# A change to a kernel

A Trainium2 kernel in Tile. Each change is traced through the code before it is run; then its result is given, and at the end why.

## The inputs

From the reference program:

~~~python
D_MODEL = 1024
BATCH = 1
SEQ = 512
DEPTH = 1
LN_EPS = 1e-5
RMS_EPS = 1e-6
GLA_HEADS = 4
GLA_DK = D_MODEL // 2
GLA_DV = D_MODEL
GLA_HK = GLA_DK // GLA_HEADS
GLA_HV = GLA_DV // GLA_HEADS
GLA_GATE_RANK = 16
GLA_TAU = 16.0
GLA_CHUNK = 64
MLA_HEADS = 8
MLA_Q_RANK = 384
MLA_KV_RANK = 256
MLA_NOPE = 128
MLA_ROPE = 64
MLA_V = 128
MLA_QK = MLA_NOPE + MLA_ROPE
ROPE_THETA = 10000.0
Q_BLOCK = 128
D_FF = 4 * D_MODEL
N_BRANCH = 2
DEEPNORM_ALPHA = (2.0 * DEPTH) ** 0.25
DEEPNORM_BETA = (8.0 * DEPTH) ** -0.25
IN_SPLITS = (GLA_DK, GLA_DK, GLA_DV, GLA_DV, GLA_GATE_RANK, MLA_Q_RANK, MLA_KV_RANK + MLA_ROPE, N_BRANCH * D_MODEL)
D_IN = sum(IN_SPLITS)
kernel_name = 'hybrid_gla_mla_deepnorm_block'
~~~

The reference program's inputs, by name, type and shape:

~~~text
x: float32 [1, 512, 1024]
positions: int32 [1, 512]
ln_in_g: float32 [1024]
ln_in_b: float32 [1024]
w_in: float32 [1, 1024, 5840]
w_gla_a2: float32 [1, 16, 512]
b_gla_a2: float32 [1, 512]
gla_norm_g: float32 [1, 1024]
w_o_gla: float32 [1, 1024, 1024]
q_a_norm_g: float32 [1, 384]
w_q_b: float32 [1, 384, 1536]
kv_a_norm_g: float32 [1, 256]
w_kv_b: float32 [1, 256, 2048]
w_o_mla: float32 [1, 1024, 1024]
b_gate: float32 [1, 2048]
w_out: float32 [1, 1024, 1024]
ln1_g: float32 [1, 1024]
ln1_b: float32 [1, 1024]
w_ff1: float32 [1, 1024, 4096]
w_ff2: float32 [1, 4096, 1024]
ln2_g: float32 [1, 1024]
ln2_b: float32 [1, 1024]
~~~

## The kernel

This version passes the check below. Parts that the changes do not touch are left out, as marked.

~~~python
import math
from contextlib import ExitStack
import numpy as np
import concourse.bass as bass
import concourse.tile as tile
from concourse import mybir
from concourse._compat import with_exitstack
F32 = mybir.dt.float32
F32R = mybir.dt.float32r
BF = mybir.dt.bfloat16
I32 = mybir.dt.int32
U8 = mybir.dt.uint8
AF = mybir.ActivationFunctionType
ALU = mybir.AluOpType
AX = mybir.AxisListType
P = 128
T = 512
D = 1024
NT = T // P
NK = D // P
LN_EPS = 1e-5
RMS_EPS = 1e-6
GH = 4
HV = 256
MH = 8
QR = 384
KVR = 256
NOPE = 128
ROPE = 64
HQ = NOPE + ROPE
DFF = 4 * D
ALPHA = 2.0 ** 0.25
C_Q, C_K, C_V, C_R, C_A, C_G = 0, 512, 1024, 2048, 3072, 3792
LAT = 720
LQ = 16
LKV = 400
LKR = 656
MAGIC = 12582912.0
# ... lines 39 to 41 left out
PI_F = float(np.nextafter(np.float32(math.pi), np.float32(0.0)))
LEVELS = (1, 2, 4, 8, 16, 32, 64)
PACK_A = P + 2 * NK
PACK_B = 3 + 2 + NK + GH + 2 * NK + 2 * NK + P + 32
@with_exitstack
def tile_hybrid_block(ctx: ExitStack, tc: tile.TileContext, I, out, dbg=None):
    nc = tc.nc
    dbg = dbg or {}
    consts = ctx.enter_context(tc.tile_pool(name="consts", bufs=1))
    pa = ctx.enter_context(tc.tile_pool(name="pa", bufs=32))
    pb = ctx.enter_context(tc.tile_pool(name="pb", bufs=22))
    sm = ctx.enter_context(tc.tile_pool(name="sm", bufs=4))
    pm = ctx.enter_context(tc.tile_pool(name="pm", bufs=4, space=bass.MemoryType.PSUM))
    px = ctx.enter_context(tc.tile_pool(name="px", bufs=4, space=bass.MemoryType.PSUM))
    pd = ctx.enter_context(tc.tile_pool(name="pd", bufs=1, space=bass.MemoryType.DRAM))
    uid = [0]
    def nm(s):
        uid[0] += 1
        return f"{s}_{uid[0]}"
    TAG_C = ('h0', 'qn', 'PT1', 'res', 'bc', 'T1', 'T2')
    TAG_W = {'wraw': 3, 'whi': 2, 'wlo': 2}
    def A(shape, dt=F32, n="a"):
        tag, bufs = ("C", 8) if n in TAG_C else (n, TAG_W[n]) if n in TAG_W else ("A", 24)
        return pa.tile(shape, dt, tag=tag, bufs=bufs, name=nm(n))
    def B(shape, dt=F32, n="b"):
        return pb.tile(shape, dt, tag="B", name=nm(n))
    def S(shape, dt=F32, n="s"):
        return sm.tile(shape, dt, tag=n, name=nm(n))
    def DR(shape, n):
        n = nm(n)
        return pd.tile(shape, F32, tag=n, name=n)
    def MM(n="mm"):
        return pm.tile([P, T], F32, tag="mm", name=nm(n))
    def PX(shape=(P, T), dt=F32, n="px"):
        return px.tile(list(shape), dt, tag="px", name=nm(n))
    def f(ap):
        return ap.bitcast(F32)
    act = nc.scalar.activation
    vtt = nc.vector.tensor_tensor
    vts = nc.vector.tensor_scalar
    stt = nc.vector.scalar_tensor_tensor
    gtt = nc.gpsimd.tensor_tensor
    mm = nc.tensor.matmul
    def bcast_row(name):
        t = A([P, D], F32, "bc")
        src = I[name]
        nc.scalar.dma_start(t, bass.AP(tensor=src.tensor, offset=src.offset, ap=[[0, P], [1, D]]))
        return t
    def split(src, hi, lo, scale=None):
        if scale is None:
            act(hi, src, AF.Copy)
            return vtt(lo, src, f(hi), op=ALU.subtract)
        else:
            act(hi, src, AF.Copy, scale=scale)
            return stt(lo, src, scale, f(hi), op0=ALU.mult, op1=ALU.subtract)
    ca = consts.tile([P, PACK_A], F32, name="ca")
    nc.scalar.dma_start(ca, I["c_pack_a"])
    xt = []
    def load_x(*tts):
        for tt in tts:
            t = A([P, D], F32, "x")
            for c in (slice(0, T), slice(T, D)) if tt == 0 else (slice(0, D),):
                nc.sync.dma_start(t[:, c], I["x"][tt * P:(tt + 1) * P, c])
            xt.append(t)
# ... lines 106 to 109 left out
    mhalf = consts.tile([P, 8], F32, name="mhalf")
    nc.vector.memset(mhalf, -0.5)
    identr = consts.tile([P, P], F32R, name="identr")
    identb = consts.tile([P, P], BF, name="identb")
    negb = consts.tile([P, P], BF, name="negb")
    stream = []
    st = {"dma": 0, "spl": 0, "gates": ()}
    DMA_AHEAD, SPLIT_AHEAD = 2, 1
    def plan(name, c0, n, k_lo=0, k_hi=None, heads=None, res=False, per=2):
        w = I[name]
        K = w.shape[0] // P
        k_hi = K if k_hi is None else k_hi
        idx = []
        for k0 in range(k_lo, k_hi, per):
            nk = min(per, k_hi - k0)
            if heads is None:
                src = w.rearrange("(k p) n -> p k n", p=P)
                dmas = [(slice(0, nk), src[:, k0:k0 + nk, c0:c0 + n], None)]
            else:
                hw, h0, nh = heads
                src = w.rearrange("(k p) (h c) -> p k h c", p=P, c=hw)
                cw = n // nh
                dmas = [(kk, src[:, k0 + kk, h0:h0 + nh, c0:c0 + cw], cw) for kk in range(nk)]
            idx.append(len(stream))
            stream.append({"dmas": dmas, "nk": nk, "n": n, "res": res})
        return {"idx": idx, "nk": k_hi - k_lo, "per": per}
# ... lines 136 to 165 left out
    def weights(pl, k):
        per = pl["per"]
        i = pl["idx"][k // per]
        pump(i)
        hi, lo = stream[i]["w"]
        return hi[:, k % per, :], lo[:, k % per, :]
    active = []
    def spawn(g):
        active.append(g)
        return g
    def step(g):
        try:
            next(g)
        except StopIteration:
            active.remove(g)
    WID = [2]
    def tick(width):
        for g in list(active[:width or WID[0]]):
            step(g)
    def finish(*gs):
        while any(g in active for g in gs):
            for g in list(active):
                if g in gs:
                    step(g)
    def part(x, i, c):
        return x[i][:, c] if isinstance(x, tuple) else x[:, i, c]
    def gemm_fm(pl, xs, n, evac, width=None, toks=slice(0, T), accs=None, guard=None):
        na = n // P
        accs = accs or [MM() for _ in range(na)]
        for k in range(pl["nk"]):
            hi, lo = weights(pl, k)
            xh, xl = part(xs[k], 0, toks), part(xs[k], 1, toks)
            first, last = k == 0, k == pl["nk"] - 1
            for a in range(na):
                c = slice(a * P, (a + 1) * P)
                o = accs[a][:, toks]
                mm(o, hi[:, c], xh, start=first, stop=False)
                mm(o, hi[:, c], xl, start=False, stop=False)
                mm(o, lo[:, c], xh, start=False, stop=last)
            if not last:
                tick(width)
        if guard:
            guard()
        if evac is not None:
            for a in range(na):
                evac(a, accs[a])
                if a == na // 2 - 1:
                    pump(pl["idx"][-1] + 1)
        tick(width)
        return accs
    def gemm_tm(pls, xs, n, evac, width=None, tts=range(NT), guard=None, ks=None, accs=None, new=None, fine=False):
        accs = {} if accs is None else accs
        share = n <= 256 and len(pls) == 1 and len(tts) == NT
        nk = pls[0]["nk"]
        for k in ks or range(nk):
            ws = [weights(pl, k) for pl in pls]
            first, last = k == 0, k == nk - 1
            for tt in tts:
                c = slice(tt * P, (tt + 1) * P)
                xh, xl = xs[k][:, 0, c], xs[k][:, 1, c]
                for j, (hi, lo) in enumerate(ws):
                    if first:
                        if share and tt % 2:
                            accs[tt, j] = accs[tt - 1, j][:, 256:]
                        else:
                            accs[tt, j] = (new or MM)()
                    o = accs[tt, j][:, :n]
                    opens = first and not (share and tt % 2)
# ... lines 234 to 242 left out
        if guard:
            guard()
        todo = [(tt, j) for tt in tts for j in range(len(pls))]
        for i, (tt, j) in enumerate(todo):
            evac(tt, j, accs[tt, j])
            if i == len(todo) // 2 - 1:
                pump(pls[-1]["idx"][-1] + 1)
        tick(width)
    HOMES = "wwrawarawawawa"
    half = LAT // 2
    PL = {}
    for i in range(2):
        PL["lat", i] = plan("w_in", C_A + i * half, half, res=True)
    PL["q"] = plan("w_in", C_Q, T)
    PL["k"] = plan("w_in", C_K, T)
    for hp in range(2):
        PL["v", hp] = plan("w_in", C_V + hp * T, T)
        PL["r", hp] = plan("w_in", C_R + hp * T, T)
    def plan_qr(g):
        PL["qr", g] = plan("w_q_b", NOPE, 4 * ROPE, heads=(HQ, 4 * g, 4))
    for mb in range(2):
        PL["g", 0, mb] = plan("w_in", C_G + mb * T, T)
    WQ = {}
    HOME = {"w": ("whi", "wlo"), "r": ("wraw", "wraw"), "a": ("xh", "xl")}
    FMO = (("11", 0), ("21", 1), ("t1", 2), ("22", 5), ("t2", 3), ("t3", 6), ("t4", 4))
    UNITS = {"g1": ("w_in", C_G + D), "yg": ("w_o_gla", 0)}
    def plan_src(key, seq, homes):
        PL[key] = []
        for n, op in enumerate(seq):
            PL[key].append(len(stream))
            stream.append({"src": lambda q=(key, op): WQ[q], "nk": 2, "n": T, "res": False, "ahead": 2,
                           "home": homes[n % len(homes)]})
    def u_src(key, i, j, hf):
        name, c0 = UNITS[key]
        src = I[name].rearrange("(k p) n -> p k n", p=P)
        return src[:, 4 * hf + i:4 * hf + i + 3:2, c0 + j * T:c0 + (j + 1) * T]
    def u_sum(key, a, to, hf, x):
        t = WQ[key, (to, hf)] = WQ[key, (a, hf)]
        vtt(t, t, x, op=ALU.add)
    for key in UNITS:
        PL[key] = []
        for op, _ in FMO:
            for hf in range(2):
                PL[key].append(len(stream))
                e = {"nk": 2, "n": T, "res": False}
                if op[0] != "t":
                    e["dmas"] = [(slice(0, 2), u_src(key, int(op[0]) - 1, int(op[1]) - 1, hf), None)]
                else:
                    e["src"] = lambda q=(key, (op, hf)): WQ[q]
                if op == "22":
                    e["post"] = lambda raw, q=(key, "t1", "t2", hf): u_sum(*q, raw)
                elif op == "t2":
                    e["post"] = lambda raw, q=(key, "t2", "t4", hf): u_sum(*q, WQ[q[0], ("21", q[3])])
                stream.append(e)
        if key == "g1":
            for br in range(2):
                plan_qr(br)
    def plan_pair(pr):
        PL["qn", pr] = plan("w_q_b", 0, 2 * P, heads=(HQ, 2 * pr, 2))
        PL["kn", pr] = plan("w_kv_b", 0, 2 * P, heads=(2 * P, 2 * pr, 2))
        PL["mv", pr] = plan("w_kv_b", P, 2 * P, heads=(2 * P, 2 * pr, 2))
    plan_pair(0)
    plan_pair(1)
    plan_pair(2)
    plan_pair(3)
    for mb in range(2):
        PL["ym", mb] = plan("w_o_mla", mb * T, T)
    def plan_zip(key, specs):
        pls = [{"idx": [], "nk": 8, "per": 2} for _ in specs]
        for k0 in range(0, 8, 2):
            for j, (name, c0, kb, res) in enumerate(specs):
                pls[j]["idx"] += plan(name, c0, T, kb + k0, kb + k0 + 2, res=res)["idx"]
        PL[key] = pls
    plan_zip("out", [("w_out", 0, 0, True), ("w_out", T, 0, True)])
    FC = 4
    F1 = [((0, 4), (4, 2), (6, 2))] + [tuple((b, 2) for b in range(0, 8, 2))] * 2 + [((0, 4), (4, 4))]
    WIN = (("11", 0, 0), ("21", 0, 1), ("11", 1, 0), ("21", 1, 1), ("T1", 0, 2), ("T1", 1, 2), ("T2", 0, 3), ("T2", 1, 3),
           ("T4", 0, 4), ("T4", 1, 4), ("22", 0, 5), ("22", 1, 5), ("T3", 0, 6), ("T3", 1, 6))
    fb = 0
    for ci in range(FC):
        nb = 8
        for b, w in F1[ci]:
            PL["f1", ci, b] = plan("w_ff1", (fb + b) * P, w * P, res=(ci == 0 and b == 0), per=8 // w)
        if ci < FC - 1:
            plan_src(("f2", ci), [(op, hf) for op, hf, _ in WIN], HOMES)
        else:
            plan_zip("f2last", [("w_ff2", 0, fb, True), ("w_ff2", T, fb, True)])
        fb += nb
    def ln_rows(src, dst, mv, on_act=False):
        bst = S([P, 2, 6], F32, "bst")
        for j in range(2):
            nc.vector.bn_stats(bst[:, j, :], src[:, j * T:(j + 1) * T])
        nc.vector.bn_aggr(mv, bst)
        vts(mv[:, 1:2], mv[:, 1:2], LN_EPS, None, op0=ALU.add)
        gtt(mv[:, 1:2], mv[:, 1:2], mhalf[:, 0:1], op=ALU.pow)
        if on_act:
            nmr = S([P, 1], F32, "nmr")
            stt(nmr, mv[:, 0:1], -1.0, mv[:, 1:2], op0=ALU.mult, op1=ALU.mult)
            act(dst, src, AF.Identity, scale=mv[:, 1:2], bias=nmr)
        else:
            vts(dst, src, mv[:, 0:1], mv[:, 1:2], op0=ALU.subtract, op1=ALU.mult)
    def ln_transpose(rows, g, b, outs, hf, alt=False, n="h0"):
        tk = slice(hf * 256, (hf + 1) * 256)
        for k in range(NK):
            if len(outs) <= k:
                outs.append(A([P, 2, T], F32R, n) if n == "h0" else (B([P, T], F32R, n), B([P, T], F32R, n)))
            p = MM() if alt and k in (4, 5) else PX()
            for i in range(2):
                nc.tensor.transpose(p[:, i * P:(i + 1) * P], rows[2 * hf + i][:, k * P:(k + 1) * P], ident)
            tmp = B([P, 256], F32, "lnt")
            hi, lo = part(outs[k], 0, tk), part(outs[k], 1, tk)
            ha = act(hi, p[:, :256], AF.Identity, scale=g[:, k:k + 1], bias=b[:, k:k + 1])
            if alt and k % 2:
                act(tmp, p[:, :256], AF.Identity, scale=g[:, k:k + 1], bias=b[:, k:k + 1])
            else:
                vts(tmp, p[:, :256], g[:, k:k + 1], b[:, k:k + 1], op0=ALU.mult, op1=ALU.add)
            hd = vtt(lo, tmp, f(hi), op=ALU.subtract)
            if n == "h1":
                st["ln"] = (ha, hd)
            else:
                if len(rawd) <= k:
                    rawd.append(DR([P, T], "hrawd"))
                nc.gpsimd.dma_start(rawd[k][:, tk], tmp)
            yield hd
    mvin = consts.tile([P, NT, 2], F32, name="mvin")
    hT, rawd = [], []
    def ln_in0():
        for tt in range(2):
            ln_rows(xt[tt], xt[tt], mvin[:, tt, :], on_act=tt == 0)
        yield from ln_transpose(xt, g_in, b_in, hT, 0, alt=True)
    pump(-1)
    last_in = list(ln_in0())[3]
    act(identr, ident, AF.Copy)
    act(identb, ident, AF.Copy)
    cb = consts.tile([P, PACK_B], F32, name="cb")
    nc.scalar.dma_start(cb, I["c_pack_b"])
    cut = np.cumsum([0, 3, 2, NK, GH, 2 * NK, NK, NK, P, 32]).tolist()
    qag, kvg, glg, bga, bgt, ln1g, ln1b, neg, invf = [cb[:, cut[i]:cut[i + 1]] for i in range(9)]
    posi = consts.tile([P, NT], I32, name="posi")
    nc.scalar.dma_start(posi, I["positions"].rearrange("(t p) -> p t", p=P))
    lmask = consts.tile([P, len(LEVELS), 64], U8, name="lmask")
    lmi = B([P, len(LEVELS), 64], I32, "lmi")
    nc.scalar.dma_start(lmi, I["c_lmask"])
    wa2 = B([80, T], F32, "wa2")
    nc.gpsimd.memset(wa2, 0.0)
    for i in range(3):
        nc.scalar.dma_start(wa2[32 * i:32 * i + 16, :], I["w_gla_a2"])
    hbg = consts.tile([P, 2 * NK], F32, name="hbg")
    cs2 = consts.tile([P, NT, ROPE], F32, name="cs2")
    sn2 = consts.tile([P, NT, ROPE], F32, name="sn2")
    def prep():
# ... lines 394 to 397 left out
        posf = consts.tile([P, NT], F32, name="posf")
# ... lines 399 to 404 left out
        angs = []
        for sh in (0.0, 0.25):
            kq = B([P, NT, 32], F32, "kq")
            vts(kq, ang, 1.0 / (2.0 * math.pi), sh, op0=ALU.mult, op1=ALU.add)
            vts(kq, kq, MAGIC, None, op0=ALU.add)
            vts(kq, kq, MAGIC, None, op0=ALU.subtract)
            r = B([P, NT, 32], F32, "rr")
            stt(r, kq, -TWO_PI_1, ang, op0=ALU.mult, op1=ALU.add)
            stt(r, kq, -TWO_PI_2, r, op0=ALU.mult, op1=ALU.add)
            stt(r, kq, -TWO_PI_3, r, op0=ALU.mult, op1=ALU.add)
            vts(r, r, sh * 2.0 * math.pi, PI_F, op0=ALU.add, op1=ALU.min)
            vts(r, r, -PI_F, None, op0=ALU.max)
            angs.append(r)
            yield
        act(sn2[:, :, 32:], angs[0], AF.Sin)
# ... lines 420 to 422 left out
        yield
    def rope(src, cs, sn, dst, tmp, tmp2):
        vtt(tmp, src, cs, op=ALU.mult)
        vtt(tmp2[..., 0:32], src[..., 32:64], sn[..., 0:32], op=ALU.mult)
        vtt(tmp2[..., 32:64], src[..., 0:32], sn[..., 32:64], op=ALU.mult)
        gtt(dst, tmp, tmp2, op=ALU.add)
    lat = [None] * NT
    def ev_lat(i):
        def e(a, j, ps):
            if lat[a] is None:
                lat[a] = A([P, LAT], F32, "lat")
            if (a + i) % 2 == 0:
                nc.vector.tensor_copy(lat[a][:, i * half:(i + 1) * half], ps[:, :half])
            else:
                act(lat[a][:, i * half:(i + 1) * half], ps[:, :half], AF.Copy)
        return e
    QK = [None] * GH
    def ev_q(a, ps):
        QK[a] = A([P, 2, T], F32, "qk")
        act(QK[a][:, 1, :], ps, AF.Copy, scale=P ** -0.5)
    def ev_k(a, ps):
        nc.vector.tensor_copy(QK[a][:, 0, :], ps)
    qlT, ckT, qld, ckd, GL, KKs = [], [], [], [], [], []
    aT = B([80, T], F32R, "aT")
    wa = B([80, T], F32R, "wa")
    def rms_T(c0, n, g, outs, rest):
        ss = S([P, NT], F32, "ss")
        for tt in range(NT):
# ... lines 451 to 460 left out
        for k in range(n // P):
# ... lines 462 to 464 left out
            yield
            o = A([P, 2, T], F32R, "latT")
            split(p, o[:, 0, :], o[:, 1, :], scale=g[:, k:k + 1])
            outs.append(o)
            rest.append(DR([P, 2, T], "latd"))
            nc.sync.dma_start(rest[-1], f(o))
    t_ln = [None]
    def latents():
        p = PX()
        for tt in range(NT):
            nc.tensor.transpose(p[:16, tt * P:(tt + 1) * P], lat[tt][:, 0:16], ident)
        act(wa, wa2, AF.Copy)
        vtt(wa[64:80], wa2[64:80], f(wa[64:80]), op=ALU.subtract)
        act(aT, wa2, AF.Copy, scale=0.0)
        yield
        for i in (0, 2):
            act(aT[32 * i:32 * i + 16], p[:16, :], AF.Copy)
        at = B([16, T], F32, "at")
        vtt(at, p[:16, :], f(aT[0:16]), op=ALU.subtract)
# ... lines 484 to 486 left out
        for h in range(GH):
# ... lines 488 to 491 left out
            g = B([P, T], F32, "g")
            vts(g, z, bga[:, h:h + 1], 0.0, op0=ALU.add, op1=ALU.min)
            azs.append(az)
            GL.append(g)
            if h % 2 == 1:
                yield
        with tc.issue_after(last.ins):
            for h in range(GH):
                last = act(azs[h], azs[h], AF.Exp, scale=-1.0)
        yield
        with tc.issue_after(last.ins):
# ... lines 503 to 508 left out
    def latents2():
        yield from rms_T(LQ, QR, qag, qlT, qld)
        qlT.clear()
        yield from rms_T(LKV, KVR, kvg, ckT, ckd)
        ckT.clear()
        kr = B([P, NT, ROPE], F32, "kr")
        kt1 = B([P, NT, ROPE], F32, "kt1")
# ... lines 516 to 520 left out
        krl = B([P, NT, 2, ROPE], F32R, "krl")
        nc.gpsimd.memset(f(krl[:, :, 1, :]), 0.0)
        for i in range(2):
            act(krh[:, :, i, :], kr, AF.Copy)
        vtt(krl[:, :, 0, :], kr, f(krh[:, :, 0, :]), op=ALU.subtract)
        yield
        KK = A([P, 2, T], F32R, "KK")
        p = PX(dt=F32R)
        for tt in range(NT):
            nc.tensor.transpose(p[:, tt * P:(tt + 1) * P], krh[:, tt].rearrange("p a b -> p (a b)"), identr)
        act(KK[:, 0, :], f(p), AF.Copy)
        p = PX(dt=F32R)
        for tt in range(NT):
            nc.tensor.transpose(p[:, tt * P:(tt + 1) * P], krl[:, tt].rearrange("p a b -> p (a b)"), identr)
        yield
        act(KK[:, 1, :], f(p), AF.Copy)
        KKs.append(KK)
    def lr(t2, s):
        v = t2[:, 0, :]
        return bass.AP(tensor=v.tensor, offset=v.offset, ap=[v.ap[0], [2 * s, T // (2 * s)], [T + s, 2], [1, s]])
    def pairs(v, s):
        return v.rearrange("p (n two s) -> p n two s", two=2, s=s)
    Vh = [None] * GH
    Rg = [None] * GH
    ogT, ogd = [None] * NK, [None] * NK
    def proj_v(hp, guard=None):
        hs = (2 * hp, 2 * hp + 1)
        def e(a, j, ps):
            for i, h in enumerate(hs):
                if Vh[h] is None:
                    Vh[h] = (A([P, NT, HV], F32R, "vh"), A([P, NT, HV], F32R, "vl"))
                split(ps[:, i * HV:(i + 1) * HV], Vh[h][0][:, a, :], Vh[h][1][:, a, :])
        gemm_tm([PL["v", hp]], hT, T, e, guard=guard)
    def proj_r(hp):
        hs = (2 * hp, 2 * hp + 1)
        def e(a, j, ps):
            th = B([P, T], F32, "th")
            act(th, ps, AF.Tanh, scale=0.5)
            for i, h in enumerate(hs):
                if Rg[h] is None:
                    Rg[h] = A([P, NT, HV], F32, "rg")
                stt(Rg[h][:, a, :], th[:, i * HV:(i + 1) * HV], 1.0, ps[:, i * HV:(i + 1) * HV],
                    op0=ALU.add, op1=ALU.mult)
        gemm_tm([PL["r", hp]], hT, T, e)
    SS = [None] * GH
    def rows(s):
        return P - s if s >= 32 else P
    def gla_levels(h):
        qk = QK[h]
        QK[h] = None
        rp = A([P, 2, T], F32, "rp")
        nc.vector.tensor_copy(rp[:, 1, :], GL[h])
        nc.gpsimd.memset(rp[:, 0, :], 0.0)
        SD = B([P, NT, P], F32, "SD")
        SDf = SD.rearrange("p t i -> p (t i)")
        s128 = s256 = None
        def advance(s):
            Rv, Pv = pairs(rp[:, 0, :], s), pairs(rp[:, 1, :], s)
            n = T // (2 * s)
            gtt(Rv[:, :, 0, :], Rv[:, :, 0, :], Pv[:, :, 1, s - 1:s].to_broadcast([P, n, s]), op=ALU.add)
            gtt(Pv[:, :, 1, :], Pv[:, :, 1, :], Pv[:, :, 0, s - 1:s].to_broadcast([P, n, s]), op=ALU.add)
        def vec(s):
            E = B([P, T], F32, "E")
            act(pairs(E, s), lr(rp, s), AF.Exp, scale=1.0 / 16.0)
            M = B([P, T], F32, "M")
            vtt(pairs(M, s), pairs(E, s), lr(qk, s), op=ALU.mult)
            if s < 256:
                advance(s)
            return M
        def take(s, p):
# ... lines 591 to 598 left out
            elif s == 128:
                s128 = B([P, 2, 2, P], F32R, "s128")
                split(p[:, :256].rearrange("p (a b) -> p a b", b=P), s128[:, 0], s128[:, 1])
            else:
                s256 = A([P, 2, 2, 2 * P], F32R, "s256")
                split(p.rearrange("p (a b) -> p a b", b=256), s256[:, 0], s256[:, 1])
        q1 = B([P, NT, 64], F32, "q1")
        act(q1, pairs(rp[:, 1, :], 1)[:, :, 1, :], AF.Exp, scale=1.0 / 16.0)
        xs = [B([P, 2, 192], F32, "x1") for _ in range(2)]
        for i in range(2):
            t2 = slice(2 * i * P, 2 * (i + 1) * P)
            act(xs[i][:, :, :P], qk[:, 1, t2].rearrange("p (t i) -> p t i", i=P), AF.Copy)
            vtt(xs[i][:, :, P:], q1[:, 2 * i:2 * i + 2, :],
                qk[:, 1, t2].rearrange("p (t n two) -> p t n two", t=2, two=2)[:, :, :, 1], op=ALU.mult)
        advance(1)
        yield
        px1 = []
        for i in range(2):
            p = PX()
            for t in range(2):
                c = slice((2 * i + t) * P, (2 * i + t + 1) * P)
                mm(p[:, t * 192:(t + 1) * 192], qk[:, 0, c], xs[i][:, t, :], start=True, stop=True)
            px1.append(p)
        s = 2
        M = vec(2)
# ... lines 624 to 631 left out
        while s < T:
            p = PX()
            if s <= 64:
                for tt in range(NT):
                    c = slice(tt * P, (tt + 1) * P)
                    mm(p[:rows(s), tt * 64:(tt + 1) * 64].rearrange("p (n s) -> p n s", s=s),
                       M[:, tt * P:tt * P + rows(s)], pairs(M[:, c], s)[:, :, 1, :], start=True, stop=True)
            elif s == 128:
                for i in range(2):
                    mm(p[:, i * P:(i + 1) * P], M[:, 2 * i * P:(2 * i + 1) * P],
                       M[:, (2 * i + 1) * P:(2 * i + 2) * P], start=True, stop=True)
            else:
                for j in range(2):
                    mm(p[:, j * 256:(j + 1) * 256], M[:, j * P:(j + 1) * P], M[:, 256:], start=True, stop=True)
# ... lines 646 to 649 left out
            if s < T:
                M = vec(s)
            yield
        sd = A([P, 2, NT, P], F32R, "sd")
        act(sd[:, 0], SD, AF.Copy)
        gtt(sd[:, 1], SD, f(sd[:, 0]), op=ALU.subtract)
        take(*prev)
        SS[h] = (sd, s128, s256)
        yield
    def gla_out(h):
        while SS[h] is None or Vh[h] is None or Rg[h] is None:
            yield
        sd, s128, s256 = SS[h]
        def blk(j, i, w):
            if i == j:
                return sd[:, w, i, :]
            if j // 2 == i // 2:
                return s128[:, w, j // 2, :]
            return s256[:, w, j, (i - 2) * P:(i - 1) * P]
        vh, vl = Vh[h]
        ss = S([P, NT], F32, "gss")
        ps = []
        for i in range(NT):
            if i % 2 == 0:
                ps.append(PX())
            o = ps[i // 2][:, (i % 2) * HV:(i % 2 + 1) * HV]
            for j in range(i + 1):
# ... lines 677 to 680 left out
            act(sq, o, AF.Square, accum_out=ss[:, i:i + 1])
            if i >= 1:
                yield
        vts(ss, ss, 4.0 / HV, 4.0 * RMS_EPS, op0=ALU.mult, op1=ALU.add)
        rs = S([P, NT], F32, "grs")
        gtt(rs, ss, mhalf[:, :NT], op=ALU.pow)
        yield
        og = [B([P, 2, HV], F32, "og") for _ in range(2)]
        for i in range(NT):
            o = ps[i // 2][:, (i % 2) * HV:(i % 2 + 1) * HV]
            stt(og[i // 2][:, i % 2, :], o, rs[:, i:i + 1], Rg[h][:, i, :], op0=ALU.mult, op1=ALU.mult)
        yield
        for kk in range(2):
            k = 2 * h + kk
            p = PX()
            for tt in range(NT):
                nc.tensor.transpose(p[:, tt * P:(tt + 1) * P], og[tt // 2][:, tt % 2, kk * P:(kk + 1) * P], ident)
            yield
            o = A([P, 2, T], F32R, "ogT")
            split(p, o[:, 0, :], o[:, 1, :], scale=glg[:, k:k + 1])
            ogT[k] = o
            r = B([P, T], F32, "ograw")
            act(r, p, AF.Copy, scale=glg[:, k:k + 1])
            ogd[k] = DR([P, T], "ograwd")
            nc.sync.dma_start(ogd[k], r)
    omT = [None] * MH
    STAG = 3
    QS = [None] * MH
    scale = HQ ** -0.5
    def mla_qr(g):
        qst = []
        def ev_qr(a, j, ps):
            src = ps[:, :4 * ROPE].rearrange("p (h c) -> p h c", c=ROPE)
            csb = cs2[:, a, None, :].to_broadcast([P, 4, ROPE])
            snb = sn2[:, a, None, :].to_broadcast([P, 4, ROPE])
            t1 = B([P, 4, ROPE], F32, "rt1")
            t2 = B([P, 4, ROPE], F32, "rt2")
            rope(src, csb, snb, t1, t1, t2)
            q2 = B([P, 4, 2, ROPE], F32R, "q2")
            split(t1, q2[:, :, 0, :], q2[:, :, 1, :], scale=scale)
            qst.append(q2)
        gemm_tm([PL["qr", g]], qlT, 4 * ROPE, ev_qr)
        def tr():
            for h in range(4):
                p = PX(dt=F32R)
                for tt in range(NT):
                    nc.tensor.transpose(p[:, tt * P:(tt + 1) * P], qst[tt][:, h].rearrange("p a b -> p (a b)"), identr)
                yield
                q = B([P, T], F32R, "QS")
                act(q, f(p), AF.Copy)
                QS[4 * g + h] = q
        return spawn(tr())
    def mla_pair(pr):
        vt = [None] * NT
        qn = [None] * 2
        kn = [None] * 2
        def ev_v(a, j, ps):
            t = B([P, 2, 256], F32R, "mv")
            split(ps[:, :256], t[:, 0, :], t[:, 1, :])
            vt[a] = t
        def ev_n(dst, sc):
            def e(a, ps):
                dst[a] = A([P, 2, T], F32R, "qn")
                split(ps, dst[a][:, 0, :], dst[a][:, 1, :], scale=sc)
            return e
        gemm_fm(PL["qn", pr], qlT, 256, ev_n(qn, scale))
        gemm_fm(PL["kn", pr], ckT, 256, ev_n(kn, None))
        return ([spawn(mla_head(2 * pr + a, a, qn[a], kn[a], vt)) for a in range(2)],
                lambda guard=None: gemm_tm([PL["mv", pr]], ckT, 256, ev_v, guard=guard))
    def mla_head(h, hl, qn, kn, vt):
        for _ in range((0 if h == MH - 1 else STAG) * hl):
            yield
        KK, qs = KKs[0], QS[h]
        Ps = []
        P02 = B([P, T], F32, "P02")
        for i in range(NT):
            n = P * (i + 1)
            nn = max(n, 2 * P)
            c = slice(i * P, (i + 1) * P)
            p = PX()
            o = p[:, :nn]
# ... lines 762 to 768 left out
            nc.vector.tensor_reduce(mx, p[:, :n], axis=AX.X, op=ALU.max, negate=True)
            Pm = P02[:, :P] if i == 0 else P02[:, P:] if i == 2 else B([P, T], F32, "Pm")
            sme = S([P, 1], F32, "sme")
            act(Pm[:, :n], p[:, :n], AF.Exp, bias=mx, accum_out=sme)
            nc.vector.reciprocal(sme, sme)
            vts(Pm[:, :n], Pm[:, :n], sme, None, op0=ALU.mult)
            Ps.append(Pm)
            if i != 0:
                yield
        PT = [A([P, 2, T], F32R, "PT0"), A([P, 2, T], F32R, "PT1"), B([P, 2, 256], F32R, "PT2")]
        plan_t = ([(i, 0, i) for i in range(4)], [(i - 1, 1, i) for i in range(1, 4)] + [(3, 3, 3)],
                  [(i - 2, 2, i) for i in range(2, 4)])
        for b, (pl, pt) in enumerate(zip(plan_t, PT)):
            n = len(pl) * P
            p = PX()
            for cc, j, i in pl:
# ... lines 785 to 788 left out
        PT0, PT1, PT2 = PT
        while vt[NT - 1] is None:
            yield
        o = PX()
        for j in range(NT):
            c = slice(hl * P, (hl + 1) * P)
            vh, vl = vt[j][:, 0, c], vt[j][:, 1, c]
            if j == 0:
# ... lines 797 to 799 left out
            elif j == 2:
                ph, pl, od = PT2[:, 0, :], PT2[:, 1, :], o[:, 256:]
            else:
                ph, pl, od = PT1[:, 0, 384:], PT1[:, 1, 384:], o[:, 384:]
            mm(od, vh, ph, start=j == 0, stop=False)
# ... lines 805 to 810 left out
    def ln_in1():
        for i in range(4):
            if i == 0:
                load_x(2)
            if i == 2:
                load_x(3)
            yield
        with tc.issue_after(last_in.ins):
            for tt in (2, 3):
                ln_rows(xt[tt], xt[tt], mvin[:, tt, :])
        yield
        yield from ln_transpose(xt, g_in, b_in, hT, 1, alt=False)
    t_ln1 = spawn(ln_in1())
    t_prep = None
    for hf in range(2):
        if hf == 1:
            finish(t_ln1)
            t_prep = spawn(prep())
        for i in range(2):
            gemm_tm([PL["lat", i]], hT, half, ev_lat(i), tts=(2 * hf, 2 * hf + 1))
    t_lat = spawn(latents())
    gemm_fm(PL["q"], hT, T, ev_q)
    t_lat2 = spawn(latents2())
    gemm_fm(PL["k"], hT, T, ev_k)
    finish(t_prep, t_lat)
    lv = [False] * GH
    def lane_levels():
        for h in range(GH):
            yield from gla_levels(h)
            lv[h] = True
    def lane_out():
        for h in range(GH):
            yield from gla_out(h)
    t_lv, t_out = spawn(lane_levels()), spawn(lane_out())
    def levels_upto(h):
        while not lv[h]:
            step(t_lv)
    WID[0] = 3
    proj_v(0)
    proj_r(0)
    finish(t_lat2)
    proj_v(1, lambda: levels_upto(1))
    proj_r(1)
    t_gla = [t_lv, t_out]
    def op_sums(srcs, rest, new, ops):
        raws = []
        for p in range(4):
            while len(raws) < min(4, p + 2):
                raws.append(A([P, 2, T], F32, "hraw"))
                for i in range(2):
                    nc.sync.dma_start(raws[-1][:, i], rest[2 * len(raws) - 2 + i])
            raw = raws[p]
            a11, a12, a21, a22 = raw[:, 0, :256], raw[:, 1, :256], raw[:, 0, 256:], raw[:, 1, 256:]
            X = A([P, 4, 256], F32, "hx")
            vtt(X[:, 0], a21, a22, op=ALU.subtract)
            vtt(X[:, 1], X[:, 0], a11, op=ALU.subtract)
            vtt(X[:, 2], a12, X[:, 1], op=ALU.add)
            vtt(X[:, 3], a11, a21, op=ALU.subtract)
            yield
            o = {0: (0, 0), 1: (1, 0), 4: (1, 1)}
            o = {ph: tuple(part(srcs[2 * p + i], w, slice(256 * h, 256 * h + 256)) for w in range(2))
                 for ph, (i, h) in o.items()}
            xs = new()
            for i in range(2):
                xh, xl = xs[i]
                split(X[:, 2 * i:2 * i + 2], xh, xl)
                o[(2, 5)[i]], o[(3, 6)[i]] = (xh[:, 0], xl[:, 0]), (xh[:, 1], xl[:, 1])
            yield
            ops.append(o)
    def u_load(key, op):
        for hf in range(2):
            t = WQ[key, (op, hf)] = A([P, 2, T], F32, "wq")
            nc.sync.dma_start(t, u_src(key, *{"21": (1, 0)}.get(op, (0, 1)), hf))
            if op != "21":
                nc.gpsimd.dma_start(t, u_src(key, *{"t1": (0, 0), "t3": (1, 1)}[op], hf), accum_op=ALU.add)
    def gemm_unit(key, ops, evac, after=None):
        bank, e1, e5, u2 = {}, {}, {}, {}
        nk = 2
        for n, (op, ph) in enumerate(FMO):
            items = PL[key][2 * n:2 * n + 2]
            for g in range(2):
                bk = ("a" if ph in (0, 3, 6, 4) else "b", g)
                opens = ph in (0, 2, 1)
                if opens:
                    bank[bk] = (PX if ph == 1 else MM)()
                o = bank[bk]
                for hf, it in enumerate(items):
                    pump(it)
                    hi, lo = stream[it]["w"]
                    for pp in range(nk):
                        while len(ops) <= nk * hf + pp:
                            tick(3)
                        xh, xl = ops[nk * hf + pp][ph]
                        for a in range(2):
                            c = slice((2 * g + a) * P, (2 * g + a + 1) * P)
                            oa = o[:, a * 256:(a + 1) * 256]
                            first = opens and hf == 0 and pp == 0 and a == 0
                            last = hf == 4 // nk - 1 and pp == nk - 1
                            mm(oa, hi[:, pp, c], xh, start=first, stop=False, skip_group_check=True)
                            mm(oa, hi[:, pp, c], xl, start=False, stop=False, skip_group_check=True)
                            mm(oa, lo[:, pp, c], xh, start=False, stop=last, skip_group_check=True)
                        if pp % 2:
                            tick(3)
                if ph == 0:
                    e1[g] = B([P, T], F32, "e1")
                    act(e1[g], o, AF.Copy)
                elif ph == 1:
                    vtt(e1[g], o, e1[g], op=ALU.add)
                    evac(0, 0, g, e1[g], None)
                elif ph == 2:
                    e5[g] = B([P, T], F32, "e5")
                    act(e5[g], o, AF.Copy)
                elif ph == 3:
                    u2[g] = B([P, T], F32, "u2")
                    act(u2[g], o, AF.Copy)
                    vtt(u2[g], bank["b", g], u2[g], op=ALU.subtract)
                    evac(1, 0, g, u2[g], None)
                elif ph == 6:
                    vtt(e5[g], e5[g], o, op=ALU.subtract)
                    evac(1, 1, g, e5[g], None)
                elif ph == 4:
                    evac(0, 1, g, o, None)
            if after:
                after(op)
    gt = [None] * NK
    def gate(br, m, ps, tk):
        if gt[m] is None:
            gt[m] = A([P, 2, T], F32, "gt")
        act(gt[m][:, br, tk], ps, AF.Tanh, scale=0.5, bias=hbg[:, br * NK + m:br * NK + m + 1])
    def ev_gate(j, i, g, ps, _):
        for a in range(2):
            gate(1, 4 * j + 2 * g + a, ps[:, a * 256:(a + 1) * 256], slice(256 * i, 256 * i + 256))
    hops = []
    def h_sums():
        yield from op_sums(hT, rawd,
                           lambda: [[B([P, 2, 256], F32R, "sh") for _ in range(2)] for _ in range(2)], hops)
    t_h = spawn(h_sums())
    u_load("g1", "t1")
    for mb in range(2):
        gemm_fm(PL["g", 0, mb], hT, T, lambda a, ps: gate(0, 4 * mb + a, ps, slice(0, T)))
    finish(*t_gla)
    def after(op):
        if op == "11":
            u_load("g1", "t3")
            u_load("g1", "21")
        if op == "t2":
            for d in qld:
                qlT.append(A([P, 2, T], F32R, "latT"))
                nc.sync.dma_start(f(qlT[-1]), d)
    def new_og():
        t = [A([P, 4, 256], F32R, "bc") for _ in range(2)]
        return [[x[:, 2 * i:2 * i + 2] for x in t] for i in range(2)]
    gemm_unit("g1", hops, ev_gate, after)
    hT = hops = None
    yops = []
    t_os = spawn(op_sums(ogT, ogd, new_og, yops))
    for g in range(2):
        mla_qr(g)
    qlT.clear()
    def ev_y(j, i, g, ps, _):
        for a in range(2):
            t = gt[4 * j + 2 * g + a][:, 0, 256 * i:256 * i + 256]
            stt(t, t, 1.0, ps[:, a * 256:(a + 1) * 256], op0=ALU.add, op1=ALU.mult)
    def after_y(op):
        if op == "11":
            u_load("yg", "t3")
            u_load("yg", "21")
        if op == "22":
            for outs, rest in ((qlT, qld), (ckT, ckd)):
                for d in rest:
                    outs.append(A([P, 2, T], F32R, "latT"))
                    nc.sync.dma_start(f(outs[-1]), d)
    mT = []
    def y_mla(mb, guard=None):
        def ev_y2(a, ps):
            g = gt[mb * 4 + a]
            stt(g[:, 1, :], g[:, 1, :], 1.0, ps, op0=ALU.add, op1=ALU.mult)
            vtt(g[:, 0, :], g[:, 0, :], g[:, 1, :], op=ALU.add)
            m = A([P, 2, T], F32R, "mT")
            st["om"] = split(g[:, 0, :], m[:, 0, :], m[:, 1, :], scale=0.5)
            mT.append(m)
        gemm_fm(PL["ym", mb], omT_lazy, T, ev_y2, guard=guard)
    class Lazy:
        def __getitem__(self, h):
            while omT[h] is None:
                tick(2)
            return omT[h]
    omT_lazy = Lazy()
    u_load("yg", "t1")
    WID[0] = 3
    gemm_unit("yg", yops, ev_y, after_y)
    ogT = yops = None
    WID[0] = 4
    t0, mv = mla_pair(0)
    mv()
    t1, mv = mla_pair(1)
    mv(lambda: finish(*t0))
    t2, mv = mla_pair(2)
    mv(lambda: finish(*t1))
    t3, mv = mla_pair(3)
    mv(lambda: finish(*t2))
    y_mla(0)
    res = []
    def residual():
        for tt in range(NT):
            t = A([P, D], F32, "res")
            nc.sync.dma_start(t, I["x"][tt * P:(tt + 1) * P, :])
            res.append(t)
            yield
        bg, bb = bcast_row("ln_in_g"), bcast_row("ln_in_b")
        yield
        act(bg, bg, AF.Copy, scale=ALPHA)
        act(bb, bb, AF.Copy, scale=ALPHA)
        yield
        while len(mT) < NK:
            yield
        for tt in range(NT):
            t = res[tt]
            with tc.issue_after(st["om"].ins):
                stt(t, t, mvin[:, tt, 0:1], bg, op0=ALU.subtract, op1=ALU.mult)
                stt(t, t, mvin[:, tt, 1:2], bb, op0=ALU.mult, op1=ALU.add)
            yield
    def ev_res(a, j, ps):
        vtt(res[a][:, j * T:(j + 1) * T], ps, res[a][:, j * T:(j + 1) * T], op=ALU.add)
    acc01 = {}
    t_res = spawn(residual())
    def out_early():
        gemm_tm(PL["out"], mT, T, None, tts=(0, 1), ks=range(4), accs=acc01, new=PX)
    y_mla(1, out_early)
    h1T = []
    def ln1(hf):
        for tt in (2 * hf, 2 * hf + 1):
            mv = S([P, 2], F32, "mv")
            ln_rows(res[tt], res[tt], mv)
        yield
        for k, _ in enumerate(ln_transpose(res, ln1g, ln1b, h1T, hf, n="h1")):
            if k % 2:
                yield
    gemm_tm(PL["out"], mT, T, ev_res, tts=(0, 1), ks=range(4, NK), accs=acc01)
    finish(t_res)
    t_ln = spawn(ln1(0))
    gemm_tm(PL["out"], mT, T, ev_res, tts=(2, 3), fine=True)
    finish(t_ln)
    st["gates"] = st["ln"]
    t_ln = spawn(ln1(1))
    accs = gemm_fm(PL["f1", 0, 0], h1T, T, None, toks=slice(0, 256))
    finish(t_ln)
    def residual1():
# ... lines 1059 to 1070 left out
    def ln2(tt, bst=None):
# ... lines 1072 to 1080 left out
        for j in range(2):
            c = slice(j * T, (j + 1) * T)
            stt(r[:, c], r[:, c], mv[:, 0:1], bg[:, c], op0=ALU.subtract, op1=ALU.mult)
            stt(r[:, c], r[:, c], mv[:, 1:2], bb[:, c], op0=ALU.mult, op1=ALU.add)
            nc.sync.dma_start(out[tt * P:(tt + 1) * P, c], r[:, c])
        yield
    def win_load(ci):
        w2 = I["w_ff2"].rearrange("(k p) n -> p k n", p=P)
        for op, i, j in (("12", 0, 1), ("11", 0, 0), ("22", 1, 1), ("21", 1, 0)):
            for hf in range(2):
                t = A([P, 2, T], F32, "wq")
                k0 = 8 * ci + 4 * hf + i
                nc.gpsimd.dma_start(t, w2[:, k0:k0 + 3:2, j * T:(j + 1) * T])
                WQ[("f2", ci), (op, hf)] = t
    def win_sums(ci):
        def held(*a, **kw):
            with ExitStack() as gates:
                if "ev" in st:
                    gates.enter_context(tc.issue_after(st["ev"].ins))
                vtt(*a, **kw)
        for hf in range(2):
# ... lines 1102 to 1111 left out
    def win_hid(R, ops):
        a11, a12, a21, a22 = R[:, 0, :256], R[:, 1, :256], R[:, 0, 256:], R[:, 1, 256:]
        X = A([P, 4, 256], F32, "hx")
# ... lines 1115 to 1125 left out
        ops[2], ops[3], ops[5], ops[6] = [(xh[:, i], xl[:, i]) for i in range(4)]
        ops[4] = (t[:, 0], t[:, 1])
# ... lines 1128 to 1130 left out
        for n, (op, hf, ph) in enumerate(WIN):
# ... lines 1132 to 1161 left out
    WT = {}
    for ci in range(FC):
# ... lines 1164 to 1168 left out
        def ev_h(a, ps):
            r = B([P, T], F32, "relu")
            act(r, ps, AF.Relu)
            if win:
# ... lines 1173 to 1175 left out
                R = ops["R"]
# ... lines 1177 to 1225 left out
_FLAT = {
# ... lines 1227 to 1232 left out
    def cols(name):
        return np.asarray(inputs[name]).reshape(-1, P).T
# ... lines 1235 to 1249 left out
def kernel(**inputs):
# ... lines 1251 to 1255 left out
    for name, a in _host(inputs).items():
        arrays[f"in_{name}_dram"] = a
        aps[name] = nc.dram_tensor(f"in_{name}_dram", a.shape, mybir.dt.from_np(a.dtype), kind="ExternalInput").ap()
    o = nc.dram_tensor("out_0_dram", (T, D), F32, kind="ExternalOutput").ap()
# ... lines 1260 to 1264 left out
~~~

## The check

Each version is built for the chip and then run in the instruction-level simulator with its race detector on. The run must end, and the outputs must be finite and agree with the reference within bounds. A version can fail by a data race, a semaphore race, a deadlock, NaN or inf, wrong values, a read of memory that it has not written, or a refusal by the build. The simulator fills memory that was never written with NaN and refuses most reads of bytes that still belong to an earlier tile. Tile gives a tile its slot at its first write; tiles of one tag take their slots in the order in which the code first writes them, while other ready work may be reordered; a deadlock over slots is found when the kernel is built. The race detector takes semaphore waits and drains, with what follows from them, as order. Queue order serves between TensorE's matmuls and transposes, except in the row-tile case below; on another engine it does not order a compute instruction's write after an earlier compute instruction's read, whatever the distance. It also counts as data races, when nothing orders them, two engines on one PSUM bank and 32-partition quadrant, reads included; two matmuls from different row tiles of one tiling mode into one bank and quadrant; and two Pool instructions in which different Q7 cores both read or both write the same 16 partitions, the cores being counted from each operand's start partition. A wait on an engine's compute instruction covers its earlier compute instructions. Most reads of SBUF or PSUM bytes last written under another tensor's name are refused, padding included.

## Change 1, to the kernel above

~~~diff
--- before.py
+++ after.py
@@ -265,7 +265,7 @@
     WQ = {}
     HOME = {"w": ("whi", "wlo"), "r": ("wraw", "wraw"), "a": ("xh", "xl")}
     FMO = (("11", 0), ("21", 1), ("t1", 2), ("22", 5), ("t2", 3), ("t3", 6), ("t4", 4))
-    UNITS = {"g1": ("w_in", C_G + D), "yg": ("w_o_gla", 0)}
+    UNITS = {"g1": ("w_in", C_G + D)}
     def plan_src(key, seq, homes):
         PL[key] = []
         for n, op in enumerate(seq):
@@ -292,16 +292,17 @@
                 if op == "22":
                     e["post"] = lambda raw, q=(key, "t1", "t2", hf): u_sum(*q, raw)
                 elif op == "t2":
-                    e["post"] = lambda raw, q=(key, "t2", "t4", hf): u_sum(*q, WQ[q[0], ("21", q[3])])
+                    e["post"] = lambda raw, q=(key, "t2", "t4", hf): u_sum(*q, WQ[key, ("21", q[3])])
                 stream.append(e)
-        if key == "g1":
-            for br in range(2):
-                plan_qr(br)
+    plan_qr(0)
+    PL["yg", 0] = plan("w_o_gla", 0, T)
     def plan_pair(pr):
         PL["qn", pr] = plan("w_q_b", 0, 2 * P, heads=(HQ, 2 * pr, 2))
         PL["kn", pr] = plan("w_kv_b", 0, 2 * P, heads=(2 * P, 2 * pr, 2))
         PL["mv", pr] = plan("w_kv_b", P, 2 * P, heads=(2 * P, 2 * pr, 2))
     plan_pair(0)
+    PL["yg", 1] = plan("w_o_gla", T, T)
+    plan_qr(1)
     plan_pair(1)
     plan_pair(2)
     plan_pair(3)
@@ -359,13 +360,9 @@
             hd = vtt(lo, tmp, f(hi), op=ALU.subtract)
             if n == "h1":
                 st["ln"] = (ha, hd)
-            else:
-                if len(rawd) <= k:
-                    rawd.append(DR([P, T], "hrawd"))
-                nc.gpsimd.dma_start(rawd[k][:, tk], tmp)
             yield hd
     mvin = consts.tile([P, NT, 2], F32, name="mvin")
-    hT, rawd = [], []
+    hT = []
     def ln_in0():
         for tt in range(2):
             ln_rows(xt[tt], xt[tt], mvin[:, tt, :], on_act=tt == 0)
@@ -542,7 +539,7 @@
         return v.rearrange("p (n two s) -> p n two s", two=2, s=s)
     Vh = [None] * GH
     Rg = [None] * GH
-    ogT, ogd = [None] * NK, [None] * NK
+    ogT = [None] * NK
     def proj_v(hp, guard=None):
         hs = (2 * hp, 2 * hp + 1)
         def e(a, j, ps):
@@ -699,10 +696,6 @@
             o = A([P, 2, T], F32R, "ogT")
             split(p, o[:, 0, :], o[:, 1, :], scale=glg[:, k:k + 1])
             ogT[k] = o
-            r = B([P, T], F32, "ograw")
-            act(r, p, AF.Copy, scale=glg[:, k:k + 1])
-            ogd[k] = DR([P, T], "ograwd")
-            nc.sync.dma_start(ogd[k], r)
     omT = [None] * MH
     STAG = 3
     QS = [None] * MH
@@ -852,14 +845,13 @@
     proj_v(1, lambda: levels_upto(1))
     proj_r(1)
     t_gla = [t_lv, t_out]
-    def op_sums(srcs, rest, new, ops):
-        raws = []
+    def op_sums(srcs, new, ops):
         for p in range(4):
-            while len(raws) < min(4, p + 2):
-                raws.append(A([P, 2, T], F32, "hraw"))
-                for i in range(2):
-                    nc.sync.dma_start(raws[-1][:, i], rest[2 * len(raws) - 2 + i])
-            raw = raws[p]
+            raw = A([P, 2, T], F32, "hraw")
+            for i in range(2):
+                h = srcs[2 * p + i]
+                vtt(raw[:, i], f(part(h, 0, slice(0, T))), f(part(h, 1, slice(0, T))), op=ALU.add)
+            yield
             a11, a12, a21, a22 = raw[:, 0, :256], raw[:, 1, :256], raw[:, 0, 256:], raw[:, 1, 256:]
             X = A([P, 4, 256], F32, "hx")
             vtt(X[:, 0], a21, a22, op=ALU.subtract)
@@ -942,7 +934,7 @@
             gate(1, 4 * j + 2 * g + a, ps[:, a * 256:(a + 1) * 256], slice(256 * i, 256 * i + 256))
     hops = []
     def h_sums():
-        yield from op_sums(hT, rawd,
+        yield from op_sums(hT,
                            lambda: [[B([P, 2, 256], F32R, "sh") for _ in range(2)] for _ in range(2)], hops)
     t_h = spawn(h_sums())
     u_load("g1", "t1")
@@ -953,33 +945,18 @@
         if op == "11":
             u_load("g1", "t3")
             u_load("g1", "21")
-        if op == "t2":
-            for d in qld:
-                qlT.append(A([P, 2, T], F32R, "latT"))
-                nc.sync.dma_start(f(qlT[-1]), d)
-    def new_og():
-        t = [A([P, 4, 256], F32R, "bc") for _ in range(2)]
-        return [[x[:, 2 * i:2 * i + 2] for x in t] for i in range(2)]
-    gemm_unit("g1", hops, ev_gate, after)
-    hT = hops = None
-    yops = []
-    t_os = spawn(op_sums(ogT, ogd, new_og, yops))
-    for g in range(2):
-        mla_qr(g)
-    qlT.clear()
-    def ev_y(j, i, g, ps, _):
-        for a in range(2):
-            t = gt[4 * j + 2 * g + a][:, 0, 256 * i:256 * i + 256]
-            stt(t, t, 1.0, ps[:, a * 256:(a + 1) * 256], op0=ALU.add, op1=ALU.mult)
-    def after_y(op):
-        if op == "11":
-            u_load("yg", "t3")
-            u_load("yg", "21")
-        if op == "22":
-            for outs, rest in ((qlT, qld), (ckT, ckd)):
+        if op in ("t2", "t4"):
+            for outs, rest in {"t2": ((qlT, qld),), "t4": ((ckT, ckd),)}[op]:
                 for d in rest:
                     outs.append(A([P, 2, T], F32R, "latT"))
                     nc.sync.dma_start(f(outs[-1]), d)
+    gemm_unit("g1", hops, ev_gate, after)
+    hT = hops = None
+    def y_gla(mb):
+        def ev_y(a, ps):
+            g = gt[mb * 4 + a]
+            stt(g[:, 0, :], g[:, 0, :], 1.0, ps, op0=ALU.add, op1=ALU.mult)
+        gemm_fm(PL["yg", mb], ogT, T, ev_y)
     mT = []
     def y_mla(mb, guard=None):
         def ev_y2(a, ps):
@@ -996,13 +973,14 @@
                 tick(2)
             return omT[h]
     omT_lazy = Lazy()
-    u_load("yg", "t1")
-    WID[0] = 3
-    gemm_unit("yg", yops, ev_y, after_y)
-    ogT = yops = None
+    mla_qr(0)
+    WID[0] = 2
+    y_gla(0)
     WID[0] = 4
     t0, mv = mla_pair(0)
     mv()
+    y_gla(1)
+    mla_qr(1)
     t1, mv = mla_pair(1)
     mv(lambda: finish(*t0))
     t2, mv = mla_pair(2)
~~~

### Trace

1. The hunks in order.
- `UNITS` loses `"yg"`, which removes the seven-product unit on `w_o_gla`.
- The `"t2"` post lambda reads `WQ[key, ...]` in place of `WQ[q[0], ...]`. The stream after g1 becomes qr0, yg0, pair0, yg1, qr1, pair1.
- `ln_transpose` drops the `hrawd` DRAM tiles and their gpsimd DMA.
- `ogd` and `ograw` (tag B) go.
- `op_sums` builds `hraw` (tag A) from hi+lo on VectorE, with one more `yield`.
- `after` loads `qlT` after "t2" and `ckT` after "t4" (tag A, `latT`). `new_og` (tag C) goes.
- `y_gla(mb)` is a plain `gemm_fm` over `ogT`.
- The order of use becomes qr0, y_gla(0), pair0, mv, y_gla(1), qr1, pair1.

2. Does the late-bound `key` name the wrong unit? The lambda reads the enclosing function's `key`, set by `for key in UNITS`, whose only value is "g1". `plan_src` and `plan_zip` have their own parameter `key`. The lambda runs when the g1 "t2" entries are pumped, and no printed line rebinds the name before then. `q[3]` is `hf` in the 4-tuple. It looks up `("g1", ("21", hf))`, written by `u_load("g1", "21")` after "11".

3. Does the order of use match the stream? Planned: g1's 14 entries, `plan_qr(0)`, yg0, qn0, kn0, mv0, yg1, `plan_qr(1)`, qn1. Used: `gemm_unit("g1")`, `mla_qr(0)`, `y_gla(0)`, `mla_pair(0)` (qn, kn), `mv()`, `y_gla(1)`, `mla_qr(1)`, `mla_pair(1)`. They agree entry by entry, so the two `whi`/`wlo` slots are claimed in the order they are consumed. The body of `pump` is left out. The new plans use the same dictionary form as `PL["q"]`.

4. Are the `hraw` sources written and legal? `hT[k]` is a `[P, 2, T]` F32R tile, so `part(h, 0, slice(0, T))` is `h[:, 0, :]`, bitcast to F32. Both 256-column halves come from `ln_transpose` with hf 0 and 1, long before `spawn(h_sums())`. The add has two SBUF inputs starting at partition 0, so the quadrant hang described in the Trainium skill, page "VectorE: DVE Perf Modes", does not arise. The output is `raw[:, i]`, 512 columns. Trip p=0 reads `hT[0]`, `hT[1]`; p=3 reads `hT[6]`, `hT[7]`. Both planes of `raw` are full before a11..a22 are read. Since lo is the residual after hi, the sum restores the value apart from lo's rounding. Nothing printed still needs `rawd`.

5. Does the extra yield starve or deadlock the sums? Before, one p took two yields; now it takes three, 13 steps in all. The two gate GEMMs give about 16 ticks with `WID[0] = 3`, and active is `[t_lv, t_out, t_h]`. Any shortfall is served by `while len(ops) <= ...: tick(3)`. For tag B, sixteen `sh` tiles appear later than before and `ograw` is gone, so B occupancy at each tick is no higher.

6. Tag A around the gates, 24 slots. At the mb0 evacuation, around the eighth tick, by estimate: KK 1, `ogT` 6, head 3 about 5 or 6, t1 `wq` 2, `gt` 4, `hraw` and `hx` 2, so 20 or 21. The exact progress of `gla_levels` is partly left out. At the mb1 evacuation `t_h` is finished by tick 13, so `hraw` and `hx` no longer count: 1+6+5 or 6+2+8 = 22 or 23. The new version also holds one `hraw` where the old one held two.

7. Tag A inside g1. After "11": KK 1 + `ogT` 8 + `gt` 8 + six `wq` = 23, with all four `ops` done before "11". After "t2": the "21" tiles have had their last read in the post, leaving at most four `wq`, so at most 21 + 3 `qlT` = 24. After "t4": `wq` is dead, giving 17 + 3 + 2 `ckT` = 22. All fit.

8. Tag A from there is the new pressure, since `ogT` lives until `y_gla(1)`. `mla_qr(0)` and `y_gla(0)` claim no A tile. Pair 0 puts qn and kn in C. Each of its two heads claims `PT0`, then presumably an output tile (the write of `omT` is left out). `PT0`'s last printed use is in the matmuls into `o`, before any evacuation of `o`, so one A tile per head is live at a time: 22 + 2 = 24. Pair 1 begins only after `y_gla(1)` has issued the last reads of `ogT`, which gives back eight. Can a first write wait on a later reader? With 24 of 24 and no further A claim before those reads, no.

9. Tag C, 8 slots. `hT` is dead when g1 ends. Pair 0 holds qn 2, kn 2 and two `PT1`: 6. When pair 1 claims, the heads of pair 0 are further on than in the old order, as `y_gla(1)` and `mla_qr(1)` ticked them.

10. Tag B, 22 slots, at `mla_qr(1)`. If both heads still held everything: mv 4, P02, two Pm and PT2 twice = 8, QS up to 4, q2 4, rope temporaries 2, total 22. By then `mv()` and the eight ticks of `y_gla(1)` have moved the heads well past the scores, so the true count is lower. It fits either way on the printed names.

11. Is `QS[h]` ready when a head reads it? `tr` for g=0 needs 5 steps; `y_gla(0)` gives 8 ticks with `WID[0] = 2` and `tr` alone active. Heads 0 to 3 therefore find a tile. `tr` for g=1 is spawned before pair 1 and sits within the first four of `active`; pair 1's GEMMs and pair 2's qn and kn tick it at least 5 times before heads 4 and 5 start.

12. PSUM. `y_gla` takes all four `MM` slots; its predecessors' accumulators are evacuated in earlier code. `mla_qr` takes two shared banks. In `px`, two heads and `tr` hold about one each: 3 of 4, with the exact yields of `mla_head` partly left out. Each `gemm_fm` accumulator is a separate full bank opened by `start=first`, so no other group's `first_mm` clears it; the page "PSUM — Partial Sum Buffer" of the Trainium skill gives the zero region as that bank.

13. Values of `y_gla`. `plan("w_o_gla", mb * T, T)` in effect has K=8, matching eight `ogT` tiles. Block a covers columns mb*512 + a*128, which is `gt[mb*4+a]`. `(tanh+1)*ps` over `[:, 0, :]` equals the old quadrant form. `ev_y2` reads that plane only after both calls. `ogT` carries `glg` through the split, the same scaling as the removed raw copy.

14. Latent reloads. `qlT` and `ckT` were cleared in `latents2`; now 3 and 2 tiles are appended once. `qlT` is no longer cleared after `mla_qr`, so indices 0..2 stay right for every pair. The DRAM tiles are written whole in `rms_T` before these reads.

15. Weighing. No certain fault was found. The riskiest new access is the A-tag `PT0`/output claim of pair 0 while all `ogT` tiles live, at 24 of 24; it closes because `y_gla(1)` finishes before `mla_pair(1)`. Left-out parts of `mla_head` and `pump` leave a small chance of a slot deadlock. The forecast is a pass.

Verdict before the run: it passes the check (chance of passing: 83 in 100).

### Result

The version passed the check.

## Why change 1 passed

A near version deadlocked:

~~~text
DeadlockException: Deadlock detected!
Tile hraw_568_2798 (needed by I-2799, InstDMACopy from kernel.py::860) is waiting for a slot of tag 'A' of pool 'pa' (bufs=24); all of that tag's slots are held by KK_211_1108, gt_488_2429, gt_489_2431, gt_493_2439, gt_494_2441, gt_536_2664, gt_537_2666, gt_541_2674, gt_542_2676, hraw_567_2795, ogT_326_1693, ogT_338_1737, ogT_388_1988, ogT_395_2024, ogT_483_2400, ogT_498_2455, ogT_546_2689, ogT_550_2701, wq_415_2099, wq_416_2102, wq_560_2768, wq_561_2771, wq_562_2774, wq_563_2776.
[cut]
~~~

From that version to this one (the hunks that bear on the fault; 6 others are left out):

~~~diff
--- before.py
+++ after.py
@@ -852,12 +846,11 @@
     proj_r(1)
     t_gla = [t_lv, t_out]
-    def op_sums(srcs, rest, new, ops):
-        raws = []
+    def op_sums(srcs, new, ops):
         for p in range(4):
-            while len(raws) < min(4, p + 2):
-                raws.append(A([P, 2, T], F32, "hraw"))
-                for i in range(2):
-                    nc.sync.dma_start(raws[-1][:, i], rest[2 * len(raws) - 2 + i])
-            raw = raws[p]
+            raw = A([P, 2, T], F32, "hraw")
+            for i in range(2):
+                h = srcs[2 * p + i]
+                vtt(raw[:, i], f(part(h, 0, slice(0, T))), f(part(h, 1, slice(0, T))), op=ALU.add)
+            yield
             a11, a12, a21, a22 = raw[:, 0, :256], raw[:, 1, :256], raw[:, 0, 256:], raw[:, 1, 256:]
             X = A([P, 4, 256], F32, "hx")
@@ -955,26 +946,16 @@
             u_load("g1", "t3")
             u_load("g1", "21")
-            spawn(op_sums(ogT, ogd, new_og, yops))
-    yops = []
-    def new_og():
-        if len(yops) > 1:
-            return new_s()
-        t = [A([P, 4, 256], F32R, "bc") for _ in range(2)]
-        return [[x[:, 2 * i:2 * i + 2] for x in t] for i in range(2)]
-    gemm_unit("g1", hops, ev_gate, after)
-    hT = hops = None
-    def ev_y(j, i, g, ps, _):
-        for a in range(2):
-            t = gt[4 * j + 2 * g + a][:, 0, 256 * i:256 * i + 256]
-            stt(t, t, 1.0, ps[:, a * 256:(a + 1) * 256], op0=ALU.add, op1=ALU.mult)
-    def after_y(op):
-        if op == "11":
-            u_load("yg", "t3")
-            u_load("yg", "21")
-        if op == "22":
-            for outs, rest in ((qlT, qld), (ckT, ckd)):
+        if op in ("t2", "t4"):
+            for outs, rest in {"t2": ((qlT, qld),), "t4": ((ckT, ckd),)}[op]:
                 for d in rest:
                     outs.append(A([P, 2, T], F32R, "latT"))
                     nc.sync.dma_start(f(outs[-1]), d)
+    gemm_unit("g1", hops, ev_gate, after)
+    hT = hops = None
+    def y_gla(mb):
+        def ev_y(a, ps):
+            g = gt[mb * 4 + a]
+            stt(g[:, 0, :], g[:, 0, :], 1.0, ps, op0=ALU.add, op1=ALU.mult)
+        gemm_fm(PL["yg", mb], ogT, T, ev_y)
     mT = []
     def y_mla(mb, guard=None):
@@ -993,12 +974,11 @@
             return omT[h]
     omT_lazy = Lazy()
-    u_load("yg", "t1")
-    WID[0] = 3
-    gemm_unit("yg", yops, ev_y, after_y)
-    ogT = yops = None
     mla_qr(0)
+    WID[0] = 2
+    y_gla(0)
     WID[0] = 4
     t0, mv = mla_pair(0)
     mv()
+    y_gla(1)
     mla_qr(1)
     t1, mv = mla_pair(1)
~~~

The rule comes from the task's check: Tile gives a slot at first write, in code order within a tag, and a slot cycle is found at build. Tag `A` has 24 slots.

Among the tightest printed places are some inside `gemm_unit("g1", ...)`. After "11" the code holds KK 1, `gt` 8, `ogT` 8 and `wq` 6 (t1, t3, "21", two halves each): 23. The near version's message lists exactly these plus `hraw_567_2795`, which makes 24, with `hraw_568_2798` waiting. There, `spawn(op_sums(ogT, ogd, new_og, yops))` ran after "11", and `while len(raws) < min(4, p + 2)` claimed two `hraw` tiles before the first subtraction that reads either. The subtraction that reads `hraw_567` first-writes `hx`, itself a tag `A` tile that comes after `hraw_568` in code order, so `hraw_567` could not be released ahead of the claim; the `wq` tiles, whose readers come in later products, are still in the message's list.

This change has no sums over `ogT`, so the count stays 23. The next claims come under `if op in ("t2", "t4")`. At "t2" the "21" tiles have had their last read in the `post`, giving at most 17 + 4 + 3 = 24. At "t4" the remaining `wq` are finished: 17 + 3 + 2 = 22. From there `ogT` lives until `y_gla(1)`, while pair 0 adds one `PT0` per head, again 24. `y_gla(1)` claims no `A` tile and stands before `mla_pair(1)`.

On a chip. No chip run of this version is shown, and a pass in the simulator leaves that open.

The trace in hindsight. The forecast was right. Step 7 decided it: its 23 after "11" is the message's holder list without `hraw_567_2795`, and its 22 recounts correctly. Step 8's 22 + 2 also recounts.

Step 10 is false in "It fits either way on the printed names". On its own assumption that the heads hold everything, `tr` for g=1 adds `QS` tiles while the q2 tiles live: mv 4 + heads 8 + old `QS` 4 + q2 4 + three new `QS` = 23, above 22. The heads' progress carries that point.

Step 6's head-3 count, step 8's output tile, step 12's `px` count and step 3's `pump` rested on left-out lines or estimates. The pass settles these slot doubts for this build.

To carry over. When a change alters how long tiles of one tag live or when reloads are issued, count the tag's live tiles at each first write in code order, including tiles claimed ahead before their first reader.
